# A change to a kernel

A Trainium2 kernel in Tile. Each change is traced through the code before it is run; then its result is given, and at the end why.

## The inputs

From the reference program:

~~~python
D_MODEL = 1024
BATCH = 1
SEQ = 256
DEPTH = 2
N_META = 16
BLOCK = 128
META_PAD = BLOCK - N_META
HEAD_DIM = 64
ROPE_THETA = 10000.0
NORM_EPS = 1e-6
NEG_INF = -1e30
SWA_HEADS = D_MODEL // (2 * HEAD_DIM)
SWA_KV_HEADS = SWA_HEADS // 4
SWA_GROUP = SWA_HEADS // SWA_KV_HEADS
SWA_WINDOW = 128
SWA_WIDTH = SWA_HEADS * HEAD_DIM
SWA_KV_WIDTH = SWA_KV_HEADS * HEAD_DIM
CONV_CHANNELS = D_MODEL // 2
CONV_WIDTH = 31
CONV_LN_EPS = 1e-5
SB_HEADS = D_MODEL // HEAD_DIM
SB_WIDTH = SB_HEADS * HEAD_DIM
AB_SPLITS = (SWA_WIDTH, SWA_KV_WIDTH, SWA_KV_WIDTH, SWA_WIDTH, 2 * CONV_CHANNELS, CONV_CHANNELS)
AB_IN = sum(AB_SPLITS)
AB_MIX = SWA_WIDTH + CONV_CHANNELS
SB_SPLITS = (SB_WIDTH, SB_WIDTH, SB_WIDTH, SB_WIDTH)
SB_IN = sum(SB_SPLITS)
N_EVEN = (DEPTH + 1) // 2
N_ODD = DEPTH // 2
N_EVEN_2 = (DEPTH + 1) // 2
N_ODD_2 = DEPTH // 2
EPS = 1e-6
GM_GROUPS = 4
GM_CH = D_MODEL // 8
GM_WIDTH = GM_GROUPS * GM_CH
GM_CHUNK = 128
POOL_WINDOWS = (2, 4, 8, 16)
def setup_inputs(seed=0):
    out = dict(first_inputs(seed))
    for name, value in second_inputs(seed + 1).items():
        if name != "x":
            out[name + "_2"] = value
    return out
def setup_inputs(seed=0):
    import zlib
    import numpy as np
    out = dict(_drawn_inputs(seed))
    spreads = {}
    factors = {'ab_sinks': 7.86,
     'ab_conv_ln_b': 3.14,
     'ada_b_2': 3.335,
     'norm_mix_2': 8.0,
     'norm_ffn_2': 43.177,
     'ev_g_v_2': 42.52,
     'ev_b_s_2': 30.042,
     'ev_pool_scale_2': 21.957,
     'od_lam_q1_2': 64.0,
     'od_lam_k1_2': 64.0,
     'od_lam_q2_2': 200.0,
     'od_lam_k2_2': 8.0,
     'od_g_sub_2': 200.0,
     'final_norm_2': 22.788}
    for name, (base, spread) in spreads.items():
        noise = np.random.default_rng([zlib.crc32(name.encode()), seed]).standard_normal(out[name].shape)
        drawn = base * np.exp(spread * noise) if base else spread * noise
        out[name] = __import__('jax').numpy.asarray(drawn.astype(out[name].dtype))
    for name, factor in factors.items():
        out[name] = (out[name] * factor).astype(out[name].dtype)
    return out
~~~

## The kernel

This version passes the check below. Parts that the changes do not touch are left out, as marked.

~~~python
from contextlib import ExitStack
import math
import numpy as np
import concourse.bass as bass
import concourse.tile as tile
from concourse import _compat, mybir
from concourse._compat import with_exitstack
from concourse.act_sets import SETS as _ACT_SETS
def _quiet(*args, **kwargs):
    pass
for _mod in (_compat, bass):
    for _name in ("log", "logger"):
# ... lines 13 to 23 left out
PSUM = bass.MemoryType.PSUM
# ... lines 25 to 27 left out
P = 128
D = 1024
NX = 256
NM = 16
T1 = NX + NM
KC = D // P
NEG = -1.0e30
def _consts():
# ... lines 36 to 55 left out
    half = 32
# ... lines 57 to 93 left out
class _Kernel:
    def __init__(self, ctx, tc, aps, const):
# ... lines 96 to 100 left out
        self.bgs = []
# ... lines 102 to 105 left out
        self.per = ctx.enter_context(tc.tile_pool(name="per", bufs=1))
        self.ring = ctx.enter_context(tc.tile_pool(name="ring", bufs=2))
        dr = ctx.enter_context(tc.tile_pool(name="dr", bufs=1, space=DRAM))
        self.dr_row = [dr.tile([1, 6144], F32, name=f"dr_row{l}") for l in range(2)]
# ... lines 110 to 120 left out
    def act(self, out, in_, func, **kw):
        if func in self.SETS:
            self.table(func)
        self.nc.scalar.activation(out=out, in_=in_, func=getattr(ACTF, func), **kw)
    def mark(self, name):
        _MARKS.append((name, int(self.nc.get_next_instruction_name().split("-")[1])))
    def uid(self, s):
        self.n_uid += 1
        return f"{s}_{self.n_uid}"
    def tick(self, ns):
        self.debt += ns
        while self.debt > 0 and self.bgs:
            try:
                self.debt -= next(self.bgs[0])
            except StopIteration:
                self.bgs.pop(0)
        if not self.bgs:
            self.debt = 0.0
    def drain(self, gen=None):
        while self.bgs and (gen is None or gen in self.bgs):
            try:
                next(self.bgs[0])
            except StopIteration:
                self.bgs.pop(0)
        self.debt = 0.0
# ... lines 146 to 148 left out
        self.raw = {}
# ... lines 150 to 154 left out
    def load(self, upto):
        while self.next_load <= min(upto, len(self.specs) - 1):
            e = self.next_load
            raw = self.ring.tile([P, 2048], F32, name=self.uid("raw"), tag="raw", bufs=2)
            self.specs[e][1](raw)
            self.raw[e] = raw
            self.next_load += 1
# ... lines 162 to 223 left out
    def u_spec(self, u):
        out = []
        for r0 in range(0, u.shape[0], 256):
            def dma(raw, r0=r0):
                src = u[r0:r0 + 256].rearrange("(c e) (a d) -> a e c d", e=32, a=4)
                for a in range(4):
                    self.nc.sync.dma_start(
                        raw[32 * a:32 * a + 32].rearrange("p (c d) -> p c d", c=8), src[a])
            out.append(("u", dma, 2))
        return out
    def v_spec(self, v):
        out = []
        for r0 in range(0, v.shape[0], 256):
            def dma(raw, r0=r0):
                self.nc.sync.dma_start(
                    raw.rearrange("p (c d) -> p c d", c=2),
                    v[r0:r0 + 256].rearrange("(c p) d -> p c d", p=P))
            out.append(("v", dma, 2))
        return out
    def linear(self, n, h, T, consume, pool, kc=KC, ns=1600):
        nc = self.nc
        hhi, hlo = h
        pend = []
        for e in range(n):
            ps = [pool.tile([P, 512], F32, name=self.uid("mm"), tag="mm", bufs=4) for _ in range(2)]
            nu = kc // 4
            for j in range(nu):
                hi, lo = self.take()
                for pas, (w, x) in enumerate(((hi, hhi), (hi, hlo), (lo, hhi))):
                    for mm in range(2):
                        for kk in range(4):
                            o = kk * 256 + mm * P
                            nc.tensor.matmul(
                                ps[mm][:, :T], w[:, o:o + P], x[:, j * 4 + kk, :T],
                                start=(j == 0 and pas == 0 and kk == 0),
                                stop=(j == nu - 1 and pas == 2 and kk == 3))
                for f in pend:
                    f()
                pend = []
                self.tick(ns)
            for mm in range(2):
                pend.append(lambda m=2 * e + mm, t=ps[mm]: consume(m, t[:, :T]))
        for f in pend:
            f()
    def linear_t(self, h, nt, consume, pool, ns=1600):
        nc = self.nc
        hhi, hlo = h
        ps = [pool.tile([P, 512], F32, name=self.uid("mm"), tag="mm", bufs=4) for _ in range(nt)]
        for j in range(KC // 2):
# ... lines 273 to 280 left out
            self.tick(ns)
        for t in range(nt):
            consume(t, ps[t])
    def colsum(self, xs, ps):
        n = len(xs)
        for i, x in enumerate(xs):
            self.nc.tensor.matmul(ps, self.ones, x, start=(i == 0), stop=(i == n - 1))
# ... lines 288 to 298 left out
    def rstd(self, x, C, T, n, eps, pool, psp, tag="aux"):
        nc = self.nc
        for c in range(C):
# ... lines 302 to 308 left out
            nc.tensor.matmul(ps[:, :T], self.ones, sq, start=(c == 0), stop=(c == C - 1))
# ... lines 310 to 312 left out
    def split(self, hi, lo, src):
        nc = self.nc
        self.act(hi, src, "Copy")
        nc.vector.tensor_sub(lo, src, hi.bitcast(F32))
    def scaled(self, x, T, gain, out, shift=None):
# ... lines 318 to 325 left out
        if shift is not None:
            s = shift.unsqueeze(2).to_broadcast([P, KC, 2])
            self.act(hhi[:, :, T:T + 2], s, "Copy")
# ... lines 329 to 334 left out
    def h_tiles(self, pool, T):
        return (pool.tile([P, KC, T], F32R, name=self.uid("hhi"), tag="hhi", bufs=1),
                pool.tile([P, KC, T], F32R, name=self.uid("hlo"), tag="hlo", bufs=1))
    def setup(self):
        nc, per, a = self.nc, self.per, self.a
        self.x2 = per.tile([P, KC, NX], F32, name="x2")
        self.ident = self.cload(per, "ident", eng=nc.sync)
        self.ones = per.tile([P, P], F32, name="ones")
        nc.vector.memset(self.ones, 1.0)
# ... lines 344 to 348 left out
        self.adab = per.tile([P, 104], F32, name="adab")
        self.cact = per.tile([P, KC], F32, name="cact")
        self.mod = [per.tile([P, 48], F32, name=f"mod{l}") for l in range(2)]
# ... lines 352 to 359 left out
        with ExitStack() as st:
            sp = st.enter_context(self.tc.tile_pool(name="setup", bufs=1))
            pp = st.enter_context(self.tc.tile_pool(name="setup_ps", bufs=1, space=PSUM))
# ... lines 363 to 367 left out
            self.load(1)
# ... lines 369 to 379 left out
            for c in range(KC):
                ps = pp.tile([P, 512], F32, name=self.uid("xt"), tag="xt", bufs=4)
                nc.tensor.transpose(ps[:, :NM], mt[:, c * P:(c + 1) * P], self.ident[:NM, :NM])
                for t in range(2):
                    nc.tensor.transpose(ps[:, NM + t * P:NM + (t + 1) * P], xin[:, t, c * P:(c + 1) * P],
                                        self.ident)
                if c % 2:
                    nc.vector.tensor_copy(self.xT[:, c, :], ps[:, :T1])
                else:
                    self.act(self.xT[:, c, :], ps[:, :T1], "Copy")
            ps = pp.tile([P, 512], F32, name="vps", tag="vps", bufs=1)
            nc.tensor.transpose(ps[:, :93], vr, self.ident[:93, :93])
            nc.vector.tensor_copy(self.vec, ps[:, :93])
            ps2 = pp.tile([P, 512], F32, name="aps", tag="aps", bufs=1)
# ... lines 394 to 449 stand in the diff
                                            in1=norm, op0=ALU.add, op1=ALU.mult)
        return g, self.mod[l][:, 24 * i:24 * i + 8], self.mod[l][:, 24 * i + 16:24 * i + 24]
    def ab_specs(self):
# ... lines 453 to 465 left out
    def ab_layer(self, pool, psp):
        nc, a, T = self.nc, self.a, T1
        tl = lambda shape, name: pool.tile(shape, F32, name=name)
# ... lines 469 to 479 left out
        ps = psp.tile([P, 512], F32, name="cwps", tag="aux")
        nc.tensor.transpose(ps[:, :124], cwr, self.ident[:124, :124])
# ... lines 482 to 487 left out
        kr = tl([P, T], "kr")
        kd = tl([P, 2, T], "kd")
        vT = tl([P, T], "vT")
# ... lines 491 to 498 stand in the diff
        r = self.rstd(self.xT, KC, T, D, 0, pool, psp)
        def conv(c):
            acc = cv[:, c, :]
            nc.vector.tensor_scalar(out=acc, in0=up[:, c, 0:T], scalar1=cw[:, 0, c:c + 1],
                                    scalar2=self.v["conv_b"][:, c:c + 1], op0=ALU.mult, op1=ALU.add)
            yield 400.0
            for j in range(1, 31):
                nc.vector.scalar_tensor_tensor(out=acc, in0=up[:, c, j:j + T], scalar=cw[:, j, c:c + 1],
                                               in1=acc, op0=ALU.mult, op1=ALU.add)
                yield 400.0
        def rope(ps, dst, cs, sn, n, off=0):
            q = pool.tile([P, n], F32, name=self.uid("rq"), tag="rq", bufs=2)
            nc.vector.tensor_mul(q, ps, r)
            rp = psp.tile([P, 512], F32, name=self.uid("rp"), tag="aux")
# ... lines 513 to 515 left out
            nc.gpsimd.tensor_mul(dst, q, cs)
            nc.gpsimd.tensor_add(dst, dst, t)
        def consume(m, ps):
# ... lines 519 to 522 left out
            elif m < 8:
                nc.vector.tensor_mul(up[:, m - 4, 30:], ps, sg[:, m - 4, :])
                self.bgs.append(conv(m - 4))
            elif m == 8:
                rope(ps, kr, cos, sin, T)
            elif m == 9:
                nc.vector.tensor_mul(vT, ps, r)
                for kv in range(2):
                    dp = psp.tile([P, 512], F32, name=self.uid("dp"), tag="aux")
                    nc.tensor.matmul(dp[:, :T], dup[:, kv * P:(kv + 1) * P], kr, start=True, stop=True)
                    self.act(kd[:, kv, :], dp[:, :T], "Copy")
                tp = psp.tile([P, 512], F32, name=self.uid("vt"), tag="aux")
                nc.tensor.transpose(tp[:NM, :P], vT[:, :NM], self.ident)
                nc.tensor.transpose(tp[:, P:2 * P], vT[:, NM:NM + P], self.ident)
                nc.tensor.transpose(tp[:, 2 * P:3 * P], vT[:, NM + P:], self.ident)
                nc.vector.tensor_copy(vv[:NM, 0, :], tp[:NM, :P])
                nc.vector.tensor_copy(vv[:, 1:, :], tp[:, P:3 * P].rearrange("p (a b) -> p a b", a=2))
            elif m < 14:
                rope(ps, qr[:, m - 10, :], cos, sin, T)
                if m == 13:
                    self.bgs.insert(0, att())
# ... lines 544 to 551 left out
        def att():
            pT = {}
            for qi, (q0, nq, nk, mask, per) in enumerate(qts):
                s = tl([P, 8, nk], f"s{qi}")
                mx = pool.tile([P, 8], F32, name=self.uid("mx"), tag="mx", bufs=2)
                for par in range(2):
                    for h0 in range(0, 4, per):
# ... lines 559 to 571 left out
                        yield 700.0
# ... lines 573 to 581 left out
                yield 300.0
# ... lines 583 to 587 left out
                yield 1500.0
                for ki in range(qi + 1):
# ... lines 590 to 592 left out
                    for h0 in range(0, 8, 4):
                        tp = psp.tile([P, 512], F32, name=self.uid("tp"), tag="s", bufs=2)
                        for hh in range(4):
                            nc.tensor.transpose(tp[:nkk, hh * nq:(hh + 1) * nq], s[:nq, h0 + hh, k0:k0 + nkk],
                                                self.ident[:nq, :nq])
                        self.act(pt[:, h0:h0 + 4, :],
                                 tp[:nkk, :4 * nq].rearrange("p (h q) -> p h q", h=4), "Copy")
                        yield 300.0
            self.pT = pT
        def pv_out():
            pT = self.pT
            for c in range(4):
                op = psp.tile([P, 512], F32, name=self.uid("o"), tag="aux")
                for hd in (2 * c, 2 * c + 1):
                    o = (hd % 2) * 64
                    kv = hd // 4
                    for qi, (q0, nq, _, _, _) in enumerate(qts):
# ... lines 610 to 613 left out
                                             start=(ki == 0), stop=(ki == qi))
                t = pool.tile([P, T], F32, name=self.uid("ao"), tag="ao", bufs=2)
                nc.vector.tensor_mul(t, op[:, :T], ga[:, c, :])
                self.split(ch[:, c, :], cl[:, c, :], t)
# ... lines 618 to 623 stand in the diff
        for c in range(4):
            nc.vector.scalar_tensor_tensor(out=cv[:, c, :], in0=ps[:, :T], scalar=-1.0 / 512, in1=cv[:, c, :],
                                           op0=ALU.mult, op1=ALU.add)
# ... lines 627 to 636 left out
        self.bgs.append(pv_out())
        self.drain()
        def c_out(m, ps):
            t = pool.tile([P, T], F32, name=self.uid("co"), tag="ao", bufs=2)
            nc.vector.tensor_mul(t, ps, gb[:, m, :])
# ... lines 642 to 648 stand in the diff
            else:
                self.act(y[:, m, :], ps, "Copy")
        self.linear(4, (ch, cl), T, y_out, psp)
        self.mark('ab_post')
# ... lines 653 to 656 left out
    def sb_layer(self, pool):
        nc, a, T = self.nc, self.a, T1
        tl = lambda shape, name: pool.tile(shape, F32, name=name)
# ... lines 660 to 662 left out
        q = tl([P, KC, NX], "sbq")
        k = tl([P, KC, T], "sbk")
        vA = tl([P, D], "sbvA")
# ... lines 666 to 677 stand in the diff
                if m < 8:
                    nc.vector.scalar_tensor_tensor(out=q[:, m, :], in0=ps[:, NM:], scalar=0.125, in1=r[:, NM:],
                                                   op0=ALU.mult, op1=ALU.mult)
                elif m < 16:
                    nc.vector.tensor_mul(k[:, m - 8, :], ps, r)
                elif m < 24:
# ... lines 684 to 688 left out
                    tp = psp.tile([P, 512], F32, name=self.uid("tp"), tag="aux")
                    nc.tensor.transpose(tp[:, 0:P], vt[:, NM:NM + P], self.ident)
                    nc.tensor.transpose(tp[:, P:2 * P], vt[:, NM + P:], self.ident)
                    nc.tensor.transpose(tp[:, 2 * P:3 * P], t.rearrange("p a b -> p (a b)"), self.ident)
                    sl = slice(c * P, (c + 1) * P)
                    nc.vector.tensor_copy(vA[:, sl], tp[:, 0:P])
                    self.act(vB[:, sl], tp[:, P:2 * P], "Copy")
                    nc.vector.tensor_copy(vM[:, sl], tp[:, 2 * P:3 * P])
# ... lines 697 to 706 stand in the diff
            y = tl([P, KC, NX], "sby")
            def y_out(m, ps):
                if m % 2:
                    nc.vector.tensor_copy(y[:, m, :], ps)
# ... lines 711 to 717 stand in the diff
                nc.vector.scalar_tensor_tensor(out=t, in0=y[:, c, :], scalar=self.v["sb_post_norm"][:, c:c + 1],
                                               in1=r, op0=ALU.mult, op1=ALU.mult)
                nc.gpsimd.tensor_add(self.x2[:, c, :], self.xT[:, c, NM:], t)
    def softplus(self, pool, z, n, tag):
# ... lines 722 to 725 left out
        self.act(e, e, "Ln", bias=self.ones[:, 0:1])
# ... lines 727 to 729 left out
    def sb_attention(self, pool, psp, tri, triM, mAB, mM, q, k, vA, vB, vM, g, oh, ol):
        nc = self.nc
        fin = {}
        def groupM(gr):
            ps = psp.tile([P, 512], F32, name=self.uid("zM"), tag="z", bufs=3)
            for i in range(4):
                hd = 4 * gr + i
                o = (hd % 2) * 64
                nc.tensor.matmul(ps[32 * i:32 * i + 32, :NX], k[o:o + 64, hd // 2, :32],
                                 q[o:o + 64, hd // 2, :], start=True, stop=True, tile_position=(o, 32 * i))
            z = pool.tile([P, NX], F32, name=self.uid("zM"), tag="zM", bufs=2)
            nc.vector.tensor_add(z, ps[:, :NX], mM)
            return z, self.softplus(pool, z, NX, "M")
        def pair_z(c):
            z = pool.tile([P, 2, 384], F32, name=self.uid("z"), tag="zz", bufs=2)
            for i in range(2):
                o = 64 * i
                pa = psp.tile([P, 512], F32, name=self.uid("z"), tag="z", bufs=3)
                nc.tensor.matmul(pa[:, :NX], k[o:o + 64, c, NM:NM + P], q[o:o + 64, c, :],
                                 start=True, stop=True)
                nc.tensor.matmul(pa[:, NX:384], k[o:o + 64, c, NM + P:], q[o:o + 64, c, P:],
                                 start=True, stop=True)
                nc.vector.tensor_add(z[:, i, :], pa[:, :384], mAB)
            zf = z.rearrange("p h q -> p (h q)")
            return z, self.softplus(pool, zf, 768, "").rearrange("p (h q) -> p h q", h=2)
        def pair_r(c, z, sp, rM):
            rs = []
            for i in range(2):
                r = psp.tile([P, 512], F32, name=self.uid("r"), tag="r", bufs=2)
                nc.tensor.matmul(r[:, :384], tri, sp[:, i, :], start=True, stop=False)
                nc.tensor.matmul(r[:, P:NX], self.ones, sp[:, i, NX:], start=False, stop=True)
                rs.append(r)
            for i in range(2):
                s = 32 * (2 * (c % 2) + i)
                nc.tensor.matmul(rM[s:s + 32, :NX], self.ones[:, :32], sp[:, i, :NX],
                                 start=False, stop=False, tile_position=(0, s))
                nc.tensor.matmul(rM[s:s + 32, P:NX], self.ones[:, :32], sp[:, i, NX:],
# ... lines 767 to 770 left out
        def pair_o(c, z, op):
            for i in range(2):
                o = 64 * i
                v0 = c * P + o
                nc.tensor.matmul(op[o:o + 64, :NX], vA[:, v0:v0 + 64], z[:, i, :NX],
                                 start=True, stop=False, tile_position=(0, o))
                nc.tensor.matmul(op[o:o + 64, P:NX], vB[:, v0:v0 + 64], z[:, i, NX:],
                                 start=False, stop=False, tile_position=(0, o))
        def group_end(gr, zM, rM, ops):
            nc.vector.tensor_sub(zM, zM, rM[:, :NX])
            self.act(zM, zM, "Exp")
            for i in range(4):
# ... lines 783 to 785 left out
                nc.tensor.matmul(ops[i // 2][o:o + 64, :NX], vM[32 * i:32 * i + 32, v0:v0 + 64],
                                 zM[32 * i:32 * i + 32, :], start=False, stop=True, tile_position=(32 * i, o))
            for j in range(2):
                c = 2 * gr + j
                t = pool.tile([P, NX], F32, name=self.uid("so"), tag="so", bufs=2)
                nc.vector.tensor_mul(t, ops[j][:, :NX], g[:, c, :])
                self.split(oh[:, c, :NX], ol[:, c, :NX], t)
# ... lines 793 to 795 left out
        for gr in range(4):
            zM, spM = M
            rM = psp.tile([P, 512], F32, name=self.uid("rM"), tag="rM", bufs=1)
            nc.tensor.matmul(rM[:, :NX], triM, spM, start=True, stop=False)
            ops = []
            for j in range(2):
# ... lines 802 to 809 left out
                ops.append(op)
# ... lines 811 to 816 left out
    def ev_layer(self, pool, psp):
        nc, a, T = self.nc, self.a, NX
        tl = lambda shape, name: pool.tile(shape, F32, name=name)
        gain, sh, g1 = self.gains(0, 0, self.v["norm_mix0"], pool)
        h = self.h_tiles(pool, T + 2)
# ... lines 822 to 837 left out
        ch = pool.tile([P, KC, T], F32R, name="ycat_hi")
        cl = pool.tile([P, KC, T], F32R, name="ycat_lo")
        for i in range(2):
            nc.gpsimd.memset(pp[i][:, :, :pad], 0.0)
        ps = psp.tile([P, 512], F32, name="wst", tag="aux")
        for g in range(4):
            nc.tensor.transpose(ps[:, g * P:(g + 1) * P], ws[:, g, :], self.ident)
# ... lines 845 to 864 left out
        def consume(m, ps):
            t, b = scale_bias(ps)
            if m < 4:
                self.act(t, t, "Gelu", bias=b)
                tp = psp.tile([P, 512], F32, name=self.uid("vtp"), tag="aux")
                for n in range(2):
                    nc.tensor.transpose(tp[:, n * P:(n + 1) * P], t[:, n * P:(n + 1) * P], self.ident)
                nc.vector.tensor_copy(vz[:, :, m * P:(m + 1) * P], tp[:, :T].rearrange("p (n c) -> p n c", n=2))
            elif m < 8:
# ... lines 874 to 877 left out
                sp = psp.tile([P, 512], F32, name=self.uid("svp"), tag="aux")
# ... lines 879 to 886 left out
                self.split(ch[:, g, :], cl[:, g, :], t)
            else:
# ... lines 889 to 898 left out
                mp = psp.tile([P, 512], F32, name=self.uid("mp"), tag="aux")
                nc.tensor.matmul(mp[:, :T], wp[:, g, :], p0[:, g, :], start=True, stop=True)
                s = self.v["pool_scale"][:, g:g + 1]
                hi = ch[:, 4 + g, :]
# ... lines 903 to 911 stand in the diff
                                                in1=self.x2[:, m, :], op0=ALU.mult, op1=ALU.add)
        return consume
    def od_specs(self):
        a = self.a
        return (self.w_spec(a["od_w_in_2"][0], range(0, 3072, 256)) + self.w_spec(a["od_w_out_2"][0], range(0, D, 256)))
    def angles(self, pool):
        nc = self.nc
        tl = lambda name, dt=F32: pool.tile([P, NX], dt, name=name, tag="ang_" + name, bufs=1)
# ... lines 920 to 946 left out
    def od_layer(self, pool, psp):
        nc, a, T = self.nc, self.a, NX
        tl = lambda shape, name: pool.tile(shape, F32, name=name)
        lam_init = 0.8 - 0.6 * math.exp(-0.3 * 1)
        gain, sh, g1 = self.gains(1, 0, self.v["norm_mix1"], pool)
        h = self.h_tiles(pool, T + 2)
# ... lines 953 to 973 left out
        oh = pool.tile([P, KC, T], F32R, name="odo_hi")
        ol = pool.tile([P, KC, T], F32R, name="odo_lo")
        def consume(m, ps):
# ... lines 977 to 981 left out
            if m < 16:
                dst = (q if m < 8 else k)[:, m % 8, :]
                rp = psp.tile([P, 512], F32, name=self.uid("rp"), tag="aux")
# ... lines 985 to 987 left out
                nc.gpsimd.tensor_mul(dst, t, cos)
                nc.gpsimd.tensor_add(dst, dst, t2)
                if m == 15:
                    self.bgs.append(att())
            else:
                c = m - 16
                tp = psp.tile([P, 512], F32, name=self.uid("vtp"), tag="aux")
                for n in range(2):
                    nc.tensor.transpose(tp[:, n * P:(n + 1) * P], t[:, n * P:(n + 1) * P], self.ident)
                nc.vector.tensor_copy(vv[:, :, c * P:(c + 1) * P], tp[:, :T].rearrange("p (n c) -> p n c", n=2))
        aT = {}
        def att():
            for qt in range(2):
# ... lines 1001 to 1005 left out
                for h0 in range(0, 8, per):
                    for mp in range(2):
# ... lines 1008 to 1017 left out
                        if qt:
                            self.act(sv[:, :, :P], pv[:, :, :P], "Copy", scale=0.125)
                        nc.vector.tensor_reduce(out=mx[:, mp * 8 + h0:mp * 8 + h0 + per], in_=sv, axis=AX.X, op=ALU.max)
                        yield 900.0
                nc.vector.tensor_scalar(out=mx, in0=mx, scalar1=-1.0, scalar2=None, op0=ALU.mult)
                for mp in range(2):
                    for hd in range(8):
# ... lines 1025 to 1027 left out
                        if hd % 4 == 3:
                            yield 400.0
                nc.vector.reciprocal(sm, sm)
                nc.vector.tensor_scalar(out=sm[:, 8:], in0=sm[:, 8:], scalar1=lam[:, 0:1], scalar2=None, op0=ALU.mult)
                for hd in range(8):
# ... lines 1033 to 1036 left out
                    yield 500.0
                for kt in range(qt + 1):
                    pt = tl([P, 8, P], f"oaT{qt}{kt}")
                    aT[qt, kt] = pt
                    for h0 in range(0, 8, 4):
                        tp = psp.tile([P, 512], F32, name=self.uid("tp"), tag="s", bufs=2)
                        for i in range(4):
                            nc.tensor.transpose(tp[:, i * P:(i + 1) * P], s[:, 0, h0 + i, kt * P:(kt + 1) * P],
                                                self.ident)
                        self.act(pt[:, h0:h0 + 4, :], tp.rearrange("p (h q) -> p h q", h=4), "Copy")
                        yield 500.0
        self.linear(12, h, T + 2, consume, psp)
        self.drain()
        self.mark('od_att2')
        down, big = 2.0 ** -16, 2.0 ** 50
        tps = []
        for qt in range(2):
            o = tl([P, 8, P], f"odo{qt}")
            for h0 in range(0, 8, 4):
# ... lines 1056 to 1061 left out
                self.act(o[:, h0:h0 + 4, :], op.rearrange("p (h d) -> p h d", h=4), "Copy")
# ... lines 1063 to 1076 left out
            tps.append(o)
        for h0 in range(0, 8, 2):
            tp = psp.tile([P, 512], F32, name=self.uid("otp"), tag="s", bufs=2)
            for i in range(2):
                for qt in range(2):
                    nc.tensor.transpose(tp[:, i * T + qt * P:i * T + (qt + 1) * P], tps[qt][:, h0 + i, :], self.ident)
# ... lines 1083 to 1092 left out
    def peer(self, l, after=None):
        nc, a, T = self.nc, self.a, NX
        tc = self.tc
        with ExitStack() as st:
            big = st.enter_context(tc.tile_pool(name=f"slots{l}", bufs=1))
            NA = 96
            slots = big.tile([P, NA * NX], F32, name=f"slots{l}")
# ... lines 1100 to 1135 left out
            with ExitStack() as s2:
# ... lines 1137 to 1153 left out
                def consume(m, ps):
# ... lines 1155 to 1182 left out
            with ExitStack() as s2:
# ... lines 1184 to 1190 left out
                def level2():
# ... lines 1192 to 1195 left out
                    pa = sc(o + 512, 256, U32)
# ... lines 1197 to 1205 left out
                    for t in range(2):
                        s2v = sv[:, t].rearrange("p (h two) k -> p h two k", two=2)
                        for h0 in (0, 4):
# ... lines 1209 to 1212 left out
                            yield 1150.0
                    for hd in range(8):
                        yield from top16([(cand[:, t, hd, :], fv[:, t, hd, :], fp[:, t, hd, :])
                                          for t in range(2)], 680.0)
                    nc.vector.tensor_scalar(out=pa, in0=fpf, scalar1=4, scalar2=None, op0=ALU.logical_shift_right)
                    nc.vector.tensor_copy(sc(o + 768, 128, BF16), pa)
                    nc.vector.tensor_scalar(out=pa, in0=fpf, scalar1=15, scalar2=None, op0=ALU.bitwise_and)
                    nc.vector.tensor_copy(sc(o + 896, 128, BF16), pa)
                    yield 1000.0
                    for t in range(2):
                        s2v = sib[:, t].rearrange("p (h two) k -> p h two k", two=2)
                        hot = [sc(s1 + 5632 + 1024 * i, 1024, BF16) for i in range(2)]
                        for i in range(2):
                            for x0 in (0, 64):
# ... lines 1227 to 1230 left out
                                yield 1150.0
                        for i in range(2):
# ... lines 1233 to 1236 left out
                            yield 1150.0
                        for w in (8, 4, 2, 1):
                            for i in range(2):
                                v = hot[i].rearrange("p (x y) -> p x y", y=16)
                                dst = v[:, :, :w] if w > 1 else ij[i][:, t, :].unsqueeze(2)
                                nc.vector.tensor_add(dst, v[:, :, :w], v[:, :, w:2 * w])
                            yield 300.0 + 130.0 * w
# ... lines 1244 to 1246 left out
                    yield 1000.0
# ... lines 1248 to 1250 left out
                    yield 1000.0
                    gt = sc(o + 1536, 256).rearrange("p (t x) -> p t x", t=2)
                    for src, dst in ((ij[0], iT), (ij[1], jT), (gt, gT)):
                        tp = psp.tile([P, 512], F32, name=self.uid("tp"), tag="tp", bufs=1)
                        for t in range(2):
                            nc.tensor.transpose(tp[:, t * P:(t + 1) * P], src[:, t, :], self.ident)
                        nc.vector.tensor_copy(dst, tp[:, :T])
                    nc.vector.tensor_scalar(out=nj, in0=jT, scalar1=-1.0, scalar2=None, op0=ALU.mult)
                    yield 1000.0
# ... lines 1260 to 1262 left out
                def gate_ab(g):
                    A = pool.tile([P, 2, P], F32, name=self.uid("A"), tag="A", bufs=4)
                    B = pool.tile([P, 2, P], F32, name=self.uid("B"), tag="B", bufs=4)
                    for i in range(2):
                        t = 2 * g + i
                        if i == 0 and g % 2 == 0:
                            self.act(B[:, i, :], self.iota, "Abs", bias=nj[:, t:t + 1])
                            self.act(B[:, i, :], B[:, i, :], "Relu", scale=-1.0, bias=self.ones[:, 0:1])
# ... lines 1271 to 1284 left out
                def gate_out(g):
# ... lines 1286 to 1288 left out
                    for buf, i0, i1 in ((slots, 0, NA), (slotb, NA, P)):
                        sl = buf.rearrange("p (i t) -> p t i", t=T)[:, 4 * g:4 * g + 4, :]
                        parts.append((sl, i0, min(max(n, i0), i1), i1))
                    for sl, i0, m, i1 in parts:
                        if m < i1:
                            self.act(sl[:, :, m - i0:], gv[:, :, m:i1], "Copy")
                    for sl, i0, m, i1 in parts:
                        if m > i0:
                            nc.vector.tensor_mul(sl[:, :, :m - i0], sl[:, :, :m - i0], gv[:, :, i0:m])
                    state["g"] = 4 * g + 4
                def gates_out():
                    while todo["out"] * 2 + 2 <= todo["mm"]:
                        gate_out(todo["out"])
                        todo["out"] += 1
                def gates_mm():
                    while todo["mm"] < todo["ab"]:
                        gate_mm(todo["mm"])
                        todo["mm"] += 1
                def gates_ab(n):
                    while n > 0 and todo["ab"] < NH:
# ... lines 1309 to 1311 left out
                self.bgs.append(level2())
                def gelu(i, ps):
                    n = state["g"]
                    sl = slot(i)
                    if n:
                        tmp = pool.tile([P, T], F32, name=self.uid("gtmp"), tag="gtmp", bufs=1)
                        self.act(tmp[:, :n], ps[:, :n], "Gelu")
                        nc.vector.tensor_mul(sl[:, :n], sl[:, :n], tmp[:, :n])
                    if n < T:
                        self.act(sl[:, n:], ps[:, n:T], "Gelu")
                    state["u"] = i + 1
                prev = None
                self.mark('U')
                due = 0.0
                for i in range(P):
# ... lines 1327 to 1334 left out
                    if prev is not None:
                        gelu(i - 1, prev)
                    prev = ps
                    if i == 49:
                        assert not self.bgs
                    if self.bgs:
                        self.tick(UTICK)
# ... lines 1342 to 1349 left out
                self.mark('Uend')
                gelu(P - 1, prev)
                while todo["out"] < T // 4:
# ... lines 1353 to 1356 left out
                self.mark('V')
            with ExitStack() as s2:
                pool = pu
                psp = s2.enter_context(tc.tile_pool(name=f"pv_ps{l}", bufs=1, space=PSUM))
                out = psp.tile([P, KC * T], F32, name=f"peer_out{l}")
                zero = pool.tile([P, 512], BF16, name=f"zero{l}", tag="gtmp", bufs=1)
                nc.vector.memset(zero, 0.0)
# ... lines 1364 to 1370 stand in the diff
                        return
                    hi = pool.tile([P, T], F32R, name=self.uid("whi"), tag="A", bufs=4)
                    lo = pool.tile([P, T], F32R, name=self.uid("wlo"), tag="B", bufs=4)
# ... lines 1374 to 1376 left out
                for i in range(P):
                    hi, lo = self.take()
                    wsplit(i + 1)
                    wh, wl = W.pop(i)
                    for pas, (v, w) in enumerate(((hi, wh), (hi, wl), (lo, wh))):
                        for c in range(KC):
# ... lines 1383 to 1399 stand in the diff
        o = pool.tile([P, 2, D], F32, name="o")
        for c in range(KC):
            t = pool.tile([P, T], F32, name=self.uid("hn"), tag="hn", bufs=3)
            nc.vector.scalar_tensor_tensor(out=t, in0=self.x2[:, c, :], scalar=self.v["final_norm"][:, c:c + 1], in1=r,
                                           op0=ALU.mult, op1=ALU.mult)
            tp = psp.tile([P, 512], F32, name=self.uid("ft"), tag="aux")
            for n in range(2):
                nc.tensor.transpose(tp[:, n * P:(n + 1) * P], t[:, n * P:(n + 1) * P], self.ident)
            self.act(o[:, :, c * P:(c + 1) * P], tp[:, :T].rearrange("p (n c) -> p n c", n=2), "Copy")
            if c % 4 == 3:
                sl = slice((c - 3) * P, (c + 1) * P)
                nc.sync.dma_start(out[0].rearrange("(n t) d -> t n d", n=2)[:, :, sl], o[:, :, sl])
def _build(ctx, tc, aps, const, out, stage=99, dbg=None):
    ctx.enter_context(tc.manual_schedule())
    k = _Kernel(ctx, tc, aps, const)
    k.v_done = 0
    def phase(name):
        st = ExitStack()
        return st, st.enter_context(tc.tile_pool(name=name, bufs=1)), \
            st.enter_context(tc.tile_pool(name=name + "_ps", bufs=2, space=PSUM))
    specs = []
    if stage in (1, 2, 99):
        specs += k.ab_specs() + k.sb_specs()
    if stage in (3, 4, 99):
        specs += k.ev_specs()
    if stage in (4, 99):
        specs += k.peer_specs(0)
    if stage in (5, 99):
        specs += k.od_specs()
    if stage == 99:
# ... lines 1430 to 1435 stand in the diff
    k.setup()
    if stage in (1, 2, 99):
        st, pool, psp = phase("ab")
        k.ab_layer(pool, psp)
        st.close()
# ... lines 1441 to 1471 stand in the diff
        k.peer(1)
        k.mark('fin')
        st, pool, psp = phase("fin")
        k.final(pool, psp, out)
        st.close()
    if dbg is not None:
        tc.nc.sync.dma_start(dbg[:, :, NM:], k.x2)
        tc.nc.sync.dma_start(dbg[:, :, :NM], k.x2[:, :, :NM])
def kernel(**inputs):
    import concourse.bacc as _bacc
    import concourse.tile as _tile
    from concourse.bass_utils import run_bass_kernel_spmd as _run
# ... lines 1484 to 1491 left out
    out = nc.dram_tensor("out_0", (1, NX, D), F32, kind="ExternalOutput").ap()
    with _tile.TileContext(nc) as tc, ExitStack() as ctx:
# ... lines 1494 to 1496 left out
~~~

## The check

Each version is built for the chip and then run in the instruction-level simulator with its race detector on. The run must end, and the outputs must be finite and agree with the reference within bounds. A version can fail by a data race, a semaphore race, a deadlock, NaN or inf, wrong values, a read of memory that it has not written, or a refusal by the build. The simulator fills memory that was never written with NaN and refuses most reads of bytes that still belong to an earlier tile. Tile gives a tile its slot at its first write; tiles of one tag take their slots in the order in which the code first writes them, while other ready work may be reordered; a deadlock over slots is found when the kernel is built.

## Change 1, to the kernel above

~~~diff
--- before.py
+++ after.py
@@ -394,56 +394,73 @@
             nc.tensor.transpose(ps2[:, :104], ar, self.ident[:104, :104])
             nc.vector.tensor_copy(self.adab, ps2[:, :104])
             self.act(self.cact, self.adab[:, 96:104], "Silu")
-    def ada(self, l, pool, psp, tag, view=None, bufs=2):
+    def ada(self, l, half, raw_at, acc_at, row, nbuf):
         nc = self.nc
         w = self.a["ada_w_2"][l]
-        if view is None:
-            acc = pool.tile([P, 6144], F32, name=f"ada_acc{l}", tag="ada_acc", bufs=1)
-        else:
-            acc = view[:, :6144]
+        c0 = half * 3072
         raws = {}
         def load(n):
+            if n >= 12:
+                return
             p, k4 = divmod(n, 2)
-            if view is None:
-                raw = pool.tile([P, 4, 512], F32, name=self.uid("ada"), tag="ada", bufs=bufs)
-            else:
-                o = 6144 + n % bufs * 2048
-                raw = view[:, o:o + 2048].rearrange("p (k m) -> p k m", k=4)
-            nc.gpsimd.dma_start(raw, w[k4 * 512:(k4 + 1) * 512, p * 512:(p + 1) * 512]
-                                .rearrange("(k p) m -> p k m", p=P))
-            raws[n] = raw
-        for n in range(bufs - 1):
+            raws[n] = raw_at(n % nbuf)
+            nc.sync.dma_start(raws[n], w[k4 * 512:(k4 + 1) * 512, c0 + p * 512:c0 + (p + 1) * 512]
+                              .rearrange("(k p) m -> p k m", p=P))
+        def total(p):
+            ps = self.aux_ps()
+            acc = acc_at(p % 2)
+            nc.tensor.matmul(ps[:1, :], self.ones[:, 0:1], acc, start=True, stop=True)
+            self.act(acc[0:1, :], ps[:1, :], "Copy")
+            nc.sync.dma_start(self.dr_row[l][:, c0 + p * 512:c0 + (p + 1) * 512], acc[0:1, :])
+        for n in range(nbuf - 1):
             load(n)
-            yield 2640.0
-        for n in range(24):
-            if n + bufs - 1 < 24:
-                load(n + bufs - 1)
+            yield 660.0
+        for n in range(12):
             raw = raws.pop(n)
             p, k4 = divmod(n, 2)
-            dst = acc[:, p * 512:(p + 1) * 512]
+            dst = acc_at(p % 2)
             for k in range(4):
                 s = self.cact[:, k4 * 4 + k:k4 * 4 + k + 1]
                 if k4 == 0 and k == 0:
                     nc.vector.tensor_scalar(out=dst, in0=raw[:, k, :], scalar1=s, scalar2=None, op0=ALU.mult)
+                    load(n + nbuf - 1)
                 else:
                     nc.vector.scalar_tensor_tensor(out=dst, in0=raw[:, k, :], scalar=s, in1=dst,
                                                    op0=ALU.mult, op1=ALU.add)
+                    if k == 0:
+                        load(n + nbuf - 1)
+                if k == 2 and k4 == 0 and p:
+                    total(p - 1)
                 yield 660.0
-        row = acc[:48, 512:640] if view is not None else pool.tile([48, P], F32, name=f"ada_row{l}")
-        for p in range(12):
-            ps = psp.tile([P, 512], F32, name=self.uid("ada_ps"), tag=tag, bufs=2)
-            nc.tensor.matmul(ps[:1, :], self.ones[:, 0:1], acc[:, p * 512:(p + 1) * 512], start=True, stop=True)
-            one = acc[0:1, p * 512:(p + 1) * 512]
-            self.act(one, ps[:1, :], "Copy")
-            yield 300.0
-        nc.sync.dma_start(self.dr_row[l], acc[0:1, :])
-        nc.sync.dma_start(row, self.dr_row[l].rearrange("o (c p) -> (o c) p", p=P))
-        for _ in range(5):
-            yield 2640.0
-        ps = psp.tile([P, 512], F32, name=self.uid("ada_ps"), tag=tag, bufs=2)
-        nc.tensor.transpose(ps[:, :48], row, self.ident[:48, :48])
-        nc.vector.tensor_add(self.mod[l], ps[:, :48], self.adab[:, 48 * l:48 * l + 48])
+        yield 1320.0
+        total(5)
+        yield 660.0
+        nc.sync.dma_start(row, self.dr_row[l][:, c0:c0 + 3072].rearrange("o (c p) -> (o c) p", p=P))
+        for _ in range(6):
+            yield 660.0
+        ps = self.aux_ps()
+        nc.tensor.transpose(ps[:, :24], row, self.ident[:24, :24])
+        sl = slice(24 * half, 24 * half + 24)
+        nc.vector.tensor_add(self.mod[l][:, sl], ps[:, :24], self.adab[:, 48 * l + 24 * half:48 * l + 24 * half + 24])
         yield 70.0
+    def ada_pool(self, l, pool):
+        raw = [pool.tile([P, 4, 512], F32, name=f"ada_raw{l}{i}") for i in range(3)]
+        acc = [pool.tile([P, 512], F32, name=f"ada_acc{l}{i}") for i in range(2)]
+        row = pool.tile([24, P], F32, name=f"ada_row{l}")
+        for half in range(2):
+            yield from self.ada(l, half, lambda i: raw[i], lambda i: acc[i], row, 3)
+    def ada_slots(self, l):
+        sl = self.slots
+        while self.v_done < 29:
+            yield 660.0
+        for half in range(2):
+            yield from self.ada(l, half,
+                                lambda i: sl[:, 1024 + 2048 * i:1024 + 2048 * (i + 1)]
+                                .rearrange("p (k m) -> p k m", k=4),
+                                lambda i: sl[:, 512 * i:512 * (i + 1)], sl[:24, 7168:7168 + P], 3)
+    def use_ps(self, psp, tag="aux", bufs=None):
+        kw = {} if bufs is None else {"bufs": bufs}
+        self.aux_ps = lambda: psp.tile([P, 512], F32, name=self.uid("aux"), tag=tag, **kw)
     def gains(self, l, i, norm, pool):
         g = pool.tile([P, KC], F32, name=self.uid("gain"), tag="gain", bufs=2)
         self.nc.vector.scalar_tensor_tensor(out=g, in0=self.mod[l][:, 24 * i + 8:24 * i + 16], scalar=1.0,
@@ -491,8 +508,6 @@
         vv = tl([P, 3, P], "vv")
         ga = tl([P, 4, T], "ga")
         gb = tl([P, 4, T], "gb")
-        ch = pool.tile([P, KC, T], F32R, name="cat_hi")
-        cl = pool.tile([P, KC, T], F32R, name="cat_lo")
         self.mark('ab_in')
         h = self.h_tiles(pool, T)
         self.scaled(self.xT, T, self.v["ab_pre_norm"], h)
@@ -618,6 +633,7 @@
                 yield 1000.0
         self.linear(11, h, T, consume, psp)
         self.drain()
+        ch, cl = self.h_tiles(pool, T)
         self.mark('ab_mid')
         ps = psp.tile([P, 512], F32, name="lnmu", tag="aux")
         self.colsum([cv[:, c, :] for c in range(4)], ps[:, :T])
@@ -642,7 +658,7 @@
             self.split(ch[:, 4 + m, :], cl[:, 4 + m, :], t)
         self.mark('ab_out')
         self.linear(2, (zh, zl), T, c_out, psp, kc=4)
-        y = tl([P, KC, T], "y")
+        y = pool.tile([P, KC, T], F32, name="y", tag="s2")
         def y_out(m, ps):
             if m % 2:
                 nc.vector.tensor_copy(y[:, m, :], ps)
@@ -666,12 +682,11 @@
         vB = tl([P, D], "sbvB")
         vM = tl([P, D], "sbvM")
         g = tl([P, KC, NX], "sbg")
-        oh = pool.tile([P, KC, T], F32R, name="sbo_hi")
-        ol = pool.tile([P, KC, T], F32R, name="sbo_lo")
         h = self.h_tiles(pool, T)
         with ExitStack() as st:
             psp = st.enter_context(self.tc.tile_pool(name="sb_ps1", bufs=2, space=PSUM))
             self.mark('sb_in')
+            self.use_ps(psp)
             self.scaled(self.xT, T, self.v["sb_pre_norm"], h)
             r = self.rstd(self.xT, KC, T, D, 0, pool, psp)
             def consume(m, ps):
@@ -697,10 +712,11 @@
                 else:
                     nc.vector.tensor_mul(g[:, m - 24, :], ps[:, NM:], r[:, NM:])
                     self.act(g[:, m - 24, :], g[:, m - 24, :], "Silu")
-            self.linear(16, h, T, consume, psp)
+            self.linear(16, h, T, consume, psp, ns=1320)
         with ExitStack() as st:
             psp = st.enter_context(self.tc.tile_pool(name="sb_ps2", bufs=2, space=PSUM))
             self.mark('sb_att')
+            oh, ol = self.h_tiles(pool, T)
             self.sb_attention(pool, psp, tri, triM, mAB, mM, q, k, vA, vB, vM, g, oh, ol)
         with ExitStack() as st:
             psp = st.enter_context(self.tc.tile_pool(name="sb_ps3", bufs=2, space=PSUM))
@@ -711,7 +727,8 @@
                 else:
                     self.act(y[:, m, :], ps, "Copy")
             self.mark('sb_out')
-            self.linear(4, (oh, ol), NX, y_out, psp)
+            self.use_ps(psp)
+            self.linear(4, (oh, ol), NX, y_out, psp, ns=1320)
             r = self.rstd(y, KC, NX, D, 0, pool, psp)
             for c in range(KC):
                 t = pool.tile([P, NX], F32, name=self.uid("pt"), tag="hn", bufs=3)
@@ -903,9 +920,11 @@
                 self.act(hi, mp[:, :T], "Identity", scale=s)
                 nc.vector.scalar_tensor_tensor(out=cl[:, 4 + g, :], in0=mp[:, :T], scalar=s, in1=hi.bitcast(F32),
                                                op0=ALU.mult, op1=ALU.subtract)
-        self.linear(6, h, T + 2, consume, psp)
+        self.use_ps(psp)
+        self.linear(6, h, T + 2, consume, psp, ns=1320)
         self.mark('ev_out')
-        self.linear(4, (ch, cl), T, self.residual(g1), psp)
+        self.linear(4, (ch, cl), T, self.residual(g1), psp, ns=1320)
+        self.drain()
     def residual(self, g):
         def consume(m, ps):
             self.nc.vector.scalar_tensor_tensor(out=self.x2[:, m, :], in0=ps, scalar=g[:, m:m + 1],
@@ -1364,7 +1383,8 @@
                 for b in range(4):
                     nc.tensor.matmul(out[:, b * 512:(b + 1) * 512], zero[:, :P], zero, start=True, stop=False)
                 if after is not None:
-                    self.bgs.append(after(pool, psp))
+                    self.use_ps(psp, "ada", 2)
+                    self.bgs.append(after)
                 W = {}
                 def wsplit(i):
                     if i >= P:
@@ -1383,17 +1403,10 @@
                             nc.tensor.matmul(out[:, c * T:(c + 1) * T], v[:, c * P:(c + 1) * P], w,
                                              start=False, stop=(i == P - 1 and pas == 2 and c % 2 == 1))
                     self.v_done = i
-                    self.tick(1300.0)
+                    self.tick(660.0)
                 self.drain()
                 for c in range(KC):
                     self.residual(g2)(c, out[:, c * T:(c + 1) * T])
-    def ada_late(self, l):
-        def gen(pool, psp):
-            nc = self.nc
-            while self.v_done < 57:
-                yield 1000.0
-            yield from self.ada(l, None, psp, "ada", view=self.slots, bufs=4)
-        return gen
     def final(self, pool, psp, out):
         nc, T = self.nc, NX
         r = self.rstd(self.x2, KC, T, D, 0, pool, psp)
@@ -1430,6 +1443,9 @@
         specs += k.peer_specs(1)
     k.plan(specs)
     k.mark('setup')
+    pa = ExitStack()
+    ada_pool = pa.enter_context(tc.tile_pool(name="ada", bufs=1))
+    ada0 = k.ada_pool(0, ada_pool)
     b1 = ExitStack()
     p1 = b1.enter_context(tc.tile_pool(name="block1", bufs=1))
     k.xT = p1.tile([P, KC, T1], F32, name="xT")
@@ -1441,31 +1457,32 @@
         if stage > 1:
             with ExitStack() as st:
                 pool = st.enter_context(tc.tile_pool(name="sb", bufs=1))
+                if stage == 99:
+                    k.bgs.append(ada0)
                 k.sb_layer(pool)
     if stage in (3, 4, 5):
         tc.nc.vector.tensor_copy(k.x2, k.xT[:, :, NM:])
     if stage != 1:
         b1.close()
     if stage in (3, 4, 99):
-        k.mark('ada0')
-        st, pool, psp = phase("ada0")
-        for _ in k.ada(0, pool, psp, "aux"):
-            pass
-        st.close()
         k.mark('ev')
         st, pool, psp = phase("ev")
+        if stage != 99:
+            k.use_ps(psp)
+            for _ in ada0:
+                pass
         k.ev_layer(pool, psp)
         st.close()
+    pa.close()
     if stage in (4, 99):
-        k.peer(0, k.ada_late(1) if stage == 99 else None)
-    if stage == 5:
-        st, pool, psp = phase("ada1")
-        for _ in k.ada(1, pool, psp, "aux"):
-            pass
-        st.close()
+        k.peer(0, k.ada_slots(1) if stage == 99 else None)
     if stage in (5, 99):
         k.mark('od')
         st, pool, psp = phase("od")
+        if stage == 5:
+            k.use_ps(psp)
+            for _ in k.ada_pool(1, pool):
+                pass
         k.od_layer(pool, psp)
         st.close()
     if stage == 99:
~~~

### Trace

1. The diff, in order.
- `ada` now makes half of a modulation row (3072 columns, six 512-wide pieces) with accessors for three raw buffers, two accumulators and one row. Loads move from `nc.gpsimd` to `nc.sync`, and totals go to `dr_row[l]` piecewise.
- `ada_pool`, `ada_slots` and `use_ps` are new.
- `ab_layer`: `ch, cl` come from tags `hhi`/`hlo` after the first linear. `y` takes tag `s2`.
- `sb_layer`: `oh, ol` come from `hhi`/`hlo`, and two `use_ps` calls and `ns=1320` are added.
- `ev_layer`: `use_ps`, `ns=1320` and a `drain()`.
- `peer`: `use_ps(psp, "ada", 2)`, `append(after)`, tick 660.
- `_build`: pool `ada` opens outside `block1` and closes after ev. `ada0` runs in the background.

2. Raw buffers in `ada`. `for n in range(nbuf - 1): load(n)` fills raw 0 and 1.
- n=0: `raws.pop(0)`, the first `tensor_scalar`, then `load(2)` into raw 2.
- n=1: k4=1, so the else branch runs at k=0 and `load(3)` goes to raw 0, whose four reads were all traced in n=0.
- n=6: `load(8)` goes to raw 2, last read by n=5.
- n=10 and 11: `load(12)` and `load(13)` return early. The last load is 11, issued at n=9.

Each n is loaded exactly once before its pop. A reload writes the same tile object, so the write-after-read wait is one that Tile inserts.

3. Accumulators. Piece p uses `acc_at(p % 2)`. At n=2 (p=1, k4=0), `total(0)` runs at k=2, and acc 0 was finished at n=1. At n=4, `tensor_scalar` overwrites acc 0, after `total(0)` traced its matmul, its copy into `acc[0:1, :]` and the DMA out. Tile tracks all three. For p=5, `total(4)` runs at n=10 and `total(5)` runs after the loop. Six pieces are stored, covering c0 to c0+3072.

Could the row read beat the stores? `dr_row` is a DRAM tile and the overlap is read after write on a tracked tile, so a wait is placed. The Trainium skill says that queue order does not order two DMAs, and here a completion semaphore does. The second half's DMA into `row` follows the first half's transpose in the trace.

4. Shapes. `ps[:1, :]` is one 512-column fp32 bank, with ones as a [128,1] stationary operand. `row` is [24,128], the source `(o c) p` is 24 by 128, and the identity is [24,24], which gives `ps[:, :24]`. `mod[l][:, 24*half : 24*half+24]` pairs with `adab` at `48*l + 24*half`. Column 24*half + c holds elements c0 + 128c onward, and c0/128 = 24*half, so the layout equals the old one. DMA touches only SBUF and DRAM, and PSUM is read by ScalarE and VectorE.

5. When is the first half ready? `gains(0, 0, ...)` in ev reads `mod[0]` columns 0 to 23 before any tick there. The yields before the final add sum to 2·660 + 48·660 + 1320 + 660 + 6·660 = 59·660 = 38940. `linear(16, ..., ns=1320)` with kc=8 ticks 32 times, for 42240. `tick` resumes the generator while the debt is positive, so the add is traced within that linear. The background list was emptied by ab's drain, so `ada0` is at its head.

The second half has about 5 units done there, 16 more from `sb_out`, then 24 and 16 from ev. Whatever remains is finished by the new `self.drain()`. peer(0), which needs columns 24 to 47, comes later.

6. Which PSUM pool does `aux_ps` hold at each resume? `sb_ps1` closes after its linear and `sb_ps2` has no `use_ps`. A resume during `sb_attention` would allocate from a closed pool. The printed lines of `sb_attention` contain no `tick`, though several of its lines are left out. In `sb_ps3` and ev the call precedes the linear. `aux` has two buffers, and each aux tile is allocated, written and read between two yields, so none is held across a tick. Banks: mm 4 plus aux 2 in these phases. In the V phase `out` takes 4 and `ada` takes 2.

7. `ada_slots`. acc lies at columns 0..1023, raw at 1024..7167 and row at 7168..7295. With 256 columns per slot, this reaches into slot 28. The gate is `while self.v_done < 29`. When `v_done` is 29, `wsplit(30)` has been called, so slots 0..28 were already consumed in program order. The old region, 14336/256 = 56 slots with gate 57, has the same form.

`sl = self.slots` is evaluated at the first resume, inside peer. After the gate opens roughly 98 ticks remain for about 118 units. `self.drain()` finishes the rest while `psp` and `slots` are still open. gains(1, 0) comes after that.

8. Reused tags in sb. h's last reader is `linear(16)`, and `oh` is first written by `split` in `group_end`, after that. `oh[:, c, :NX]` is written for c = 0..7, and the output linear reads with T=NX, so no unwritten column is read. A bufs=1 slot can be handed over without a cycle.

9. Reused tags in ab. `ch` is created after `linear(11)` and `drain()`, the last visible use of h. `pv_out` writes chunks 0..3, `c_out` writes 4..7, and the closures bind late. The question is whether `zh, zl` live in `hhi`/`hlo`: they would then be alive while `pv_out` writes `ch`, and the slot would deadlock. Their allocation is in lines left out, and no printed line puts them there.

`y` is [128,8,272] under tag `s2`. `s2` is the attention tile of qi=2, whose last reads are the transposes in `att()`, drained before. `pT` holds separate tiles. `y_out` writes every m.

10. Space and nesting. The `ada` pool adds 24576 + 4096 + 512 = 29184 bytes per partition. Ab gives back 17408 for `ch`/`cl` and up to 8704 for `y`, a net of about 3 KiB. Sb gives back 17408. No total can be formed. The pool opens before `block1` and closes after it and after ev, so the nesting holds. Creating its tiles late, under newer pools, is how `ring` already behaves when `load(1)` runs inside the setup pool.

11. Sync queue. Every added DMA waits only on work traced earlier, and the ring loads behind it likewise, so no cycle appears. Moving the loads there changes timing only.

12. Weighing. No fault follows from the printed lines. The riskiest new access is the write into `slots` during V, closed by `while self.v_done < 29` against slot 28. After it comes the `hhi` handover in ab, which rests partly on unseen allocations. The unformed space total and any unseen tick in `sb_attention` also remain. The forecast is a pass, with a slot deadlock or a lack of space as the likeliest alternatives.

Verdict before the run: it passes the check (chance of passing: 77 in 100).

### Result

The version passed the check.

## Why change 1 passed

A near version read memory that it had not written, or went out of bounds:

~~~text
RuntimeError: Attempt to read data for sbuf tensor mod0_90 (id: 15) accessed memory that's uninitialized
~~~

From that version to this one:

~~~diff
--- before.py
+++ after.py
@@ -713,5 +713,5 @@
                     nc.vector.tensor_mul(g[:, m - 24, :], ps[:, NM:], r[:, NM:])
                     self.act(g[:, m - 24, :], g[:, m - 24, :], "Silu")
-            self.linear(16, h, T, consume, psp, ns=660)
+            self.linear(16, h, T, consume, psp, ns=1320)
         with ExitStack() as st:
             psp = st.enter_context(self.tc.tile_pool(name="sb_ps2", bufs=2, space=PSUM))
@@ -729,5 +729,5 @@
             self.mark('sb_out')
             self.use_ps(psp)
-            self.linear(4, (oh, ol), NX, y_out, psp, ns=660)
+            self.linear(4, (oh, ol), NX, y_out, psp, ns=1320)
             r = self.rstd(y, KC, NX, D, 0, pool, psp)
             for c in range(KC):
@@ -922,7 +922,7 @@
                                                op0=ALU.mult, op1=ALU.subtract)
         self.use_ps(psp)
-        self.linear(6, h, T + 2, consume, psp, ns=800)
+        self.linear(6, h, T + 2, consume, psp, ns=1320)
         self.mark('ev_out')
-        self.linear(4, (ch, cl), T, self.residual(g1), psp, ns=800)
+        self.linear(4, (ch, cl), T, self.residual(g1), psp, ns=1320)
         self.drain()
     def residual(self, g):
~~~

It could most easily have broken at the hand-over of `mod[0]`. `ada0` is now a background generator, and `gains(0, 0, self.v["norm_mix0"], pool)` in `ev_layer` reads its result with no `drain()` printed between `append(ada0)` and that read. Tile orders only traced writes, so the `tensor_add` into `self.mod[l][:, sl]` has to be traced first. This rule is Tile's: it takes dependencies from accesses in the order in which they are traced.

Before that add the first half yields 59·660 = 38940. `self.linear(16, h, T, consume, psp, ns=1320)` ticks 16·2 = 32 times, which gives 42240, so the add falls in the 30th tick. `sb_out` adds another 8 ticks.

The near version had `ns=660` in both linears: 21120 + 5280 = 26400, short of 38940. The add was therefore untraced when `gains` read, and the simulator reported `mod0_90` as uninitialized. The message does not name the reading instruction; likely it is the one in `gains`. The change from `ns=800` in ev comes after that read and cannot cure it.

The second half has 61 units of 660 available by the end of ev against 59 needed, and ev's `self.drain()`, present in both versions, would finish whatever remained before `peer`.

On a chip. No chip run of this version is shown, and a pass in the simulator leaves that open.

The trace in hindsight. The forecast was right. Step 5 decided it, with the right cause: 38940 against 42240, recounted, and the near version's message confirms that this budget is what matters. One detail of step 5 is wrong: `gains` itself reads only columns 8 to 15 of `mod[0]` and returns columns 0 to 7 and 16 to 23 as views; the last eight, `g1`, are read by `residual` in the `ev_out` linear, after ticks. One `tensor_add` writes all 24 columns, so the conclusion of step 5 stands.

Step 6 rested on left-out lines of `sb_attention`, step 9 on the unseen allocation of `zh, zl`, and step 10 on a space total that could not be formed. The pass settles that none of these stops the build or the simulator run. Step 9's reading that `y` shares the slot of the `s2` attention tile also leans on how an untagged tile gets its tag, which the pass does not show directly.

To carry over. When straight-line work becomes a budgeted background generator, add up its yields before the final write and compare them with the ticks traced before the first reader, unless a drain stands between.
